# A change to a kernel

A Trainium2 kernel in Tile for eight cores. Each change is traced through the code before it is run; then its result is given, and at the end why.

## The inputs

From the reference program:

~~~python
D_MODEL = 1024
BATCH = 1
SEQ = 512
DEPTH = 1
HEAD_DIM = 64
N_Q_HEADS = 16
N_KV_HEADS = 4
GROUP = N_Q_HEADS // N_KV_HEADS
ATTN_WIDTH = N_Q_HEADS * HEAD_DIM
KV_WIDTH = N_KV_HEADS * HEAD_DIM
WINDOW = 128
BLOCK = 128
CONV_CH = D_MODEL
CONV_WIDTH = 31
D_FF = 4 * D_MODEL
N_BUCKETS = 32
MAX_DISTANCE = 128
EPS = 1e-6
NEG = -1e30
Q_END = ATTN_WIDTH
K_END = Q_END + KV_WIDTH
V_END = K_END + KV_WIDTH
GLU_END = V_END + 2 * CONV_CH
IN_WIDTH = GLU_END + 2 * D_MODEL
kernel_name = "hybrid_swa_sink_conformer_gated_block"
_drawn_inputs = setup_float32
def setup_float32(seed: int = 0) -> dict:
    key = jax.random.key(0)
    ks = jax.random.split(key, 20)
    f32 = jnp.float32
    def nrm(k, shape, scale):
        return jax.random.normal(k, shape, f32) * scale
    L = DEPTH
    return {
        "x": nrm(ks[0], (BATCH, SEQ, D_MODEL), 1.0),
        "norm_mix_g": 1.0 + nrm(ks[1], (L, D_MODEL), 0.02),
        "w_in": nrm(ks[2], (L, D_MODEL, IN_WIDTH), D_MODEL ** -0.5),
        "q_norm_g": 1.0 + nrm(ks[3], (L, HEAD_DIM), 0.02),
        "k_norm_g": 1.0 + nrm(ks[4], (L, HEAD_DIM), 0.02),
        "attn_sinks": nrm(ks[5], (L, N_Q_HEADS), 0.5),
        "rel_bias": nrm(ks[6], (N_BUCKETS, N_Q_HEADS), 0.5),
        "w_attn_o": nrm(ks[7], (L, ATTN_WIDTH, D_MODEL), ATTN_WIDTH ** -0.5),
        "w_dw": nrm(ks[8], (L, CONV_WIDTH, CONV_CH), CONV_WIDTH ** -0.5),
        "b_dw": nrm(ks[9], (L, CONV_CH), 0.02),
        "conv_ln_g": 1.0 + nrm(ks[10], (L, CONV_CH), 0.02),
        "conv_ln_b": nrm(ks[11], (L, CONV_CH), 0.02),
        "w_conv_out": nrm(ks[12], (L, CONV_CH, D_MODEL), CONV_CH ** -0.5),
        "w_out": nrm(ks[13], (L, D_MODEL, D_MODEL), D_MODEL ** -0.5),
        "norm_mlp_g": 1.0 + nrm(ks[14], (L, D_MODEL), 0.02),
        "w_ff1": nrm(ks[15], (L, D_MODEL, D_FF), D_MODEL ** -0.5),
        "w_ff2": nrm(ks[16], (L, D_FF, D_MODEL), D_FF ** -0.5),
    }
def setup_float32(seed=0):
    import zlib
    import numpy as np
    out = dict(_drawn_inputs(seed))
    spreads = {}
    factors = {'norm_mix_g': 6.096,
     'q_norm_g': 8.0,
     'k_norm_g': 8.0,
     'attn_sinks': 41.795,
     'b_dw': 14.329,
     'conv_ln_g': 29.256,
     'conv_ln_b': 28.194,
     'norm_mlp_g': 8.787}
    for name, (base, spread) in spreads.items():
        noise = np.random.default_rng([zlib.crc32(name.encode()), seed]).standard_normal(out[name].shape)
        drawn = base * np.exp(spread * noise) if base else spread * noise
        out[name] = __import__('jax').numpy.asarray(drawn.astype(out[name].dtype))
    for name, factor in factors.items():
        out[name] = (out[name] * factor).astype(out[name].dtype)
    return out
def setup_inputs():
    return {k: jnp.asarray(v).astype(jnp.bfloat16) for k, v in setup_float32(0).items()}
~~~

## The kernel

This version passes the check below. Lines that stand in the diff are not repeated here, as marked.

~~~python
import numpy as np
import ml_dtypes
import concourse.bass as bass
from concourse import mybir
from concourse.libnrt import (
    TRN2_NUM_CORES_PER_NODE,
    PhysicalAddress,
    get_dma_mask_from_physical,
    logical_to_physical_core_id,
)
BF = mybir.dt.bfloat16
F32 = mybir.dt.float32
ALU = mybir.AluOpType
ACTF = mybir.ActivationFunctionType
AX = mybir.AxisListType
NEG = -1e30
EPS = 1e-6
def input_shard_spec():
    ax = ("core_a", "core_b", "hbm")
    return {
        "attn_sinks": (None, ax),
        "rel_bias": (None, ax),
        "w_attn_o": (None, None, "hbm"),
        "w_dw": (None, None, ax),
        "b_dw": (None, ax),
        "conv_ln_g": (None, ax),
        "conv_ln_b": (None, ax),
        "w_conv_out": (None, None, "hbm"),
        "w_out": (None, "hbm", None),
        "w_ff1": (None, None, "hbm"),
        "w_ff2": (None, None, "hbm"),
    }
def _bucket(n):
    if n < 16:
        return n
    v = 16 + int(np.float32(np.log(np.float32(n) / np.float32(16))) / np.float32(np.log(8.0)) * np.float32(16))
    return min(v, 31)
def _constants():
    c = np.zeros((32, 272), np.float32)
    for i in range(128):
        c[_bucket(127 - i), i] = 1.0
    for q in range(4):
        for e in range(36):
            if 0 <= 30 - e + q <= 30:
                c[30 - e + q, 128 + 36 * q + e] = 1.0
    return c.astype(ml_dtypes.bfloat16)
def kernel(tc, ins, outs):
    nc = tc.nc
    out = outs[0]
    GROUPS = [list(range(8))]
    PE, V, S, G, SY = nc.tensor, nc.vector, nc.scalar, nc.gpsimd, nc.sync
    cst_d = nc.inline_tensor(_constants(), name="cst_tab")
    scr = nc.dram_tensor("bias_scr", [2, 384], BF)
    pid = nc.partition_id()
    tv = G.snap(G.partition_id() // 2)
    fg = G.snap(G.partition_id() % 2 * 4)
    SW = tc.sbuf_pool(name="sbuf", bufs=1)
    PS = tc.psum_pool(name="psum", bufs=1)
    with SW as P, PS as Q, tc.manual_schedule():
        def sb(name, shape, dt=BF, tag=None):
            return P.tile(shape, dt, name=name, tag=tag or name)
# ... lines 62 to 90 stand in the diff
            return a.rearrange("(k p) n -> p k n", p=128)
        wao = sb("wao", [128, 8, 512])
        wco = sb("wco", [128, 8, 512])
        wou = sb("wou", [128, 4, 1024])
        w1 = sb("w1", [128, 8, 2048])
        w2 = [sb(f"w2{j}", [128, 16, 512]) for j in range(2)]
        w2v = rows(ins["w_ff2"][0])
        fh = pid % 2
        queue = []
# ... lines 100 to 108 stand in the diff
        for c0, c1 in ((0, 768), (768, 1536), (1536, 2048)):
            for k in range(8):
                later((c1 - c0) / 1280, w1[:, k, c0:c1], rows(ins["w_ff1"][0])[:, k, c0:c1])
        for j in range(2):
            i = 0
            for n in [1, 2] * 5 + [1]:
                later(0.4 * n, w2[j][:, i:i + n, :], lambda j=j, i=i, n=n: w2v[:, bass.ds((fh if j == 0 else (1 - fh)) * 16 + i, n), :])
                i += n
        budget = [-0.5]
        flow = [True]
# ... lines 119 to 125 stand in the diff
                d = SY.dma_start(out=o, in_=i() if callable(i) else i)
                tc.add_manual_dep(d.ins, ins_.ins.name, mybir.DependencyInfo(mybir.DependencyClass.Sync, mybir.DependencyReason.DATA), reason="pace")
        def mm(o, **kw):
            r = PE.matmul(o, **kw)
            n = 1
            for x in o.shape[1:]:
# ... lines 132 to 160 stand in the diff
            V.tensor_reduce(dlt[:], ident[:].rearrange("a (q c) -> a c q", q=4), axis=AX.X, op=ALU.add)
# ... lines 162 to 250 stand in the diff
        rH = sb("rH", [128, 8, 128])
        rG = sb("rG", [128, 4, 256])
        rS = sb("rS", [128, 8, 8], F32)
        rX = sb("rX", [128, 8, 128])
        rM = sb("rM", [128, 16, 128])
        rF = sb("rF", [128, 4, 1024])
        with tc.collective(replica_groups=GROUPS, shared_outs=[rO[:], rH[:], rG[:], rS[:], rX[:], rM[:], rF[:]], sems=10) as cc:
            sG, sS, sH, sO, sX0, sX1, sM0, sM1, sF0, sF1 = cc.sems
            def arms():
                for arm in tc.SwitchCoreId([mybir.EngineType.Pool], n=TRN2_NUM_CORES_PER_NODE):
                    base = arm.logical - arm.logical % 8
                    r = arm.logical % 8
                    phys = lambda q: logical_to_physical_core_id(base + q, arm.node_id_4, trn_type="TRN2")
                    def send(dst_ap, src_ap, sem, q):
                        dst = phys(q)
                        pa = PhysicalAddress.from_phys(dst)
                        cc.remote_dma(dst_ap, src_ap, remote_sem=sem, pid=pa.pnc, routing_id=pa.rid,
                                      dma_engine_mask=get_dma_mask_from_physical(arm.pa.phys, dst))
# ... lines 269 to 335 stand in the diff
            es = sb("es", [128, 8], F32)
# ... lines 337 to 343 stand in the diff
                    qv = qz[:, h, b * 128:(b + 1) * 128]
                    if b == 0:
                        mm(o[:, 0:128], lhsT=ident[:], rhs=negt[:], start=True, stop=True)
                        mm(o[:, 128:256], lhsT=flip[:], rhs=bias[:, h, 128:256], start=True, stop=False)
                        mm(o[:, 128:256], lhsT=qv, rhs=kn[:, 0:128], start=False, stop=True)
                    else:
                        mm(o[:, :], lhsT=flip[:], rhs=bias[:, h, :], start=True, stop=False)
                        mm(o[:, :], lhsT=qv, rhs=kn[:, (b - 1) * 128:(b + 1) * 128], start=False, stop=True)
            def smax(h):
                hb = slice(4 * h, 4 * h + 4)
                for i in range(2):
                    V.tensor_reduce(mx[:, 4 * h + 2 * i:4 * h + 2 * i + 2], sc[h][i][:], axis=AX.X, op=ALU.max)
                V.tensor_scalar(ngm[:, hb], mx[:, hb], snkb[:, h:h + 1], -1.0, op0=ALU.max, op1=ALU.mult)
            def sexp(h):
                hb = slice(4 * h, 4 * h + 4)
                S.activation(es[:, hb], ngm[:, hb], ACTF.Exp, bias=snkb[:, h:h + 1])
                for b in range(4):
                    S.activation(pr[:, h, b, :], sc[h][b // 2][:, b % 2, :], ACTF.Exp, bias=ngm[:, 4 * h + b:4 * h + b + 1], accum_out=ssum[:, 4 * h + b:4 * h + b + 1])
            def snorm(h):
                hb = slice(4 * h, 4 * h + 4)
                V.tensor_tensor(rden[:, hb], ssum[:, hb], es[:, hb], op=ALU.add)
# ... lines 365 to 441 stand in the diff
            for i in range(2):
                qs = slice(2 * i, 2 * i + 2)
                rq_ = slice(2 - 2 * i, 4 - 2 * i)
                V.tensor_scalar(zz[:, qs, :], xnT[i][:], cols[:, 32:33], cols[:, 33:34], op0=ALU.mult, op1=ALU.add)
# ... lines 446 to 465 stand in the diff
                        mm(p[:, c, :], lhsT=w[:, k, c * 128:(c + 1) * 128], rhs=r[:, k, :], start=(k == 0), stop=(k == 7))
            def wo(m, cs, last=False):
                for d in range(8):
                    for c in cs:
                        mm(xp[d // 2][:, d % 2, :], lhsT=wou[:, c, d * 128:(d + 1) * 128], rhs=m[:, c, :], start=False, stop=last and d % 2 == 1 and c == cs[-1])
            m1 = sb("m1", [128, 4, 128])
            m2 = sb("m2", [128, 4, 128])
# ... lines 473 to 485 stand in the diff
            px = sb("px", [128, 8, 128], tag="px")
            for i in range(2):
                S.activation(px[:, 4 * i:4 * i + 2, :], xp[2 * i][:], ACTF.Copy, scale=0.5)
                V.tensor_scalar(px[:, 4 * i + 2:4 * i + 4, :], xp[2 * i + 1][:], 0.5, None, op0=ALU.mult)
            for r, send, incs in arms():
                send(rX[:, 0:4, :], px[:, 0:4, :], sX0, r ^ 1)
                send(rX[:, 4:8, :], px[:, 4:8, :], sX1, r ^ 1)
                cc.wait_inc(sX0, incs(r ^ 1, r), acquire=[rX[:, 0:4, :]])
                cc.wait_inc(sX1, incs(r ^ 1, r), acquire=[rX[:, 4:8, :]])
            warm(4, "b6")
            x2 = sb("x2", [128, 8, 128])
            ug = sb("ug", [128, 8, 128], tag="pT")
            for i in range(2):
                V.tensor_tensor(x2[:, 4 * i:4 * i + 4, :], px[:, 4 * i:4 * i + 4, :], rX[:, 4 * i:4 * i + 4, :], op=ALU.add)
                for d in (0, 1, 3):
                    d += 4 * i
                    V.tensor_scalar(ug[:, d, :], x2[:, d, :], cols[:, 44 + d:45 + d], None, op0=ALU.mult)
                d = 4 * i + 2
                S.activation(ug[:, d, :], x2[:, d, :], ACTF.Copy, scale=cols[:, 44 + d:45 + d])
            xsq = sb("xsq", [128, 8, 128], tag="xsq")
# ... lines 506 to 512 stand in the diff
                        mm(fp[i][:, c, :], lhsT=w1[:, k, (4 * i + c) * 128:(4 * i + c + 1) * 128], rhs=ug[:, k, :],
                                  start=(k == 0 and c == 0), stop=(k == 7 and c == 3))
            rl = [sb(f"rl{i}", [128, 4, 128], F32, tag=f"f{i % 2}") for i in range(4)]
            ff1(0, range(0, 4))
            ff1(1, range(0, 4))
            ff1(0, range(4, 8))
            ff1(1, range(4, 8))
            for i in range(2, 4):
                ff1(i, range(8))
            for i in range(4):
                S.activation(rl[i][:], fp[i][:], ACTF.Relu)
                V.tensor_tensor(hm[:, 4 * i:4 * i + 4, :], rl[i][:], rl[i][:], op=ALU.mult)
            G.tensor_copy(xw[:], x2[:, bass.ds(fg, 4), :])
            for r, send, incs in arms():
                send(rM[:, 0:8, :], hm[:, 0:8, :], sM0, r ^ 1)
# ... lines 528 to 534 stand in the diff
            V.tensor_scalar(r2[:], q_s[:], 1.0 / 1024, EPS, op0=ALU.mult, op1=ALU.add)
            V.reciprocal(r2[:], r2[:])
            xt = ps("xt", [128, 512], BF, tag="b5")
            for d in range(4):
                PE.transpose(xt[:, d * 128:(d + 1) * 128], xw[:, d, :], ident[:])
            xh = sb("xh", [128, 512])
            S.copy(xh[:], xt[:])
            ff = sb("ff", [128, 512])
            y_ps = [ps(f"y_ps{j}", [128, 256], tag=f"b{j}") for j in range(2)]
            for k in range(16):
                for j in range(2):
                    mm(y_ps[j][:], lhsT=hm[:, k, :], rhs=w2[0][:, k, j * 256:(j + 1) * 256], start=(k == 0), stop=False)
            for j in range(2):
                for k in range(16):
                    mm(y_ps[j][:], lhsT=rM[:, k, :], rhs=w2[1][:, k, j * 256:(j + 1) * 256], start=False, stop=(k == 15))
                V.scalar_tensor_tensor(ff[:, j * 256:(j + 1) * 256], y_ps[j][:], r2[:], xh[:, j * 256:(j + 1) * 256], op0=ALU.mult, op1=ALU.add)
            for r, send, incs in arms():
                for j, s in ((0, sF0), (1, sF1)):
                    c0 = (r % 2) * 512 + j * 256
                    send(rF[:, r // 2, c0:c0 + 256], ff[:, j * 256:(j + 1) * 256], s, 0)
                if r == 0:
                    for j, s in ((0, sF0), (1, sF1)):
                        cc.wait_inc(s, sum(incs(q, 0) for q in range(8)), acquire=[rF[:, :, f * 512 + j * 256:f * 512 + j * 256 + 256] for f in range(2)])
            with tc.If(pid == 0):
                ov = out[0].rearrange("(t p) c -> p t c", p=128)
# ... lines 560 to 563 stand in the diff
~~~

## The check

Each version is built for the chip and then run in the instruction-level simulator with its race detector on. The run must end, and the outputs must be finite and agree with the reference within bounds. A version can fail by a data race, a semaphore race, a deadlock, NaN or inf, wrong values, a read of memory that it has not written, or a refusal by the build. The simulator fills memory that was never written with NaN and refuses most reads of bytes that still belong to an earlier tile. Tile gives a tile its slot at its first write; tiles of one tag take their slots in the order in which the code first writes them, while other ready work may be reordered; a deadlock over slots is found when the kernel is built.

## Change 1, to the kernel above

~~~diff
--- before.py
+++ after.py
@@ -62,29 +62,39 @@
         def ps(name, shape, dt=F32, tag=None):
             return Q.tile(shape, dt, name=name, tag=tag or name)
         LNX, XTH = "natural_log_exp_and_others", "exp_and_others"
-        S.preload_act_table_set(LNX)
         xs = sb("xs", [128, 4, 1024])
         st = sb("st", [42, 128])
         st2 = sb("st2", [10, 128])
-        for t in range(4):
-            (SY if t % 2 == 0 else S).dma_start(out=xs[:, t, :], in_=ins["x"][0, t * 128:(t + 1) * 128, :])
         cst = sb("cst", [32, 272])
         relb = sb("relb", [32, 2])
         snk = sb("snk", [1, 2])
         brow = sb("brow", [1, 128])
-        SY.dma_start(out=st[0:31, :], in_=ins["w_dw"][0])
-        SY.dma_start(out=st[34:42, :], in_=ins["norm_mix_g"][0].rearrange("(k p) -> k p", p=128))
+        ones = sb("ones", [128, 128])
+        wz = sb("wz", [128, 512])
+        V.memset(wz[:], 0.0)
+        V.memset(ones[:], 1.0)
+        ident = sb("ident", [128, 128])
+        for t in range(4):
+            (SY if t % 2 == 0 else S).dma_start(out=xs[:, t, :], in_=ins["x"][0, t * 128:(t + 1) * 128, :])
         S.dma_start(out=cst[:], in_=cst_d[:, :])
-        S.dma_start(out=brow[:], in_=ins["b_dw"][:, :])
+        S.preload_act_table_set(LNX)
+        G.dma_start(out=st[34:42, :], in_=ins["norm_mix_g"][0].rearrange("(k p) -> k p", p=128))
+        G.dma_start(out=st[0:31, :], in_=ins["w_dw"][0])
         G.dma_start(out=st[31:32, :], in_=ins["b_dw"][:, :])
         G.dma_start(out=st[32:33, :], in_=ins["conv_ln_g"][:, :])
         G.dma_start(out=st[33:34, :], in_=ins["conv_ln_b"][:, :])
         wi = sb("wi", [128, 8, 768])
         wv = ins["w_in"][0].rearrange("(k p) n -> p k n", p=128)
         kvh = pid // 2
-        for c0, w, off in ((256, 128, pid * 128), (384, 64, kvh * 64 + 1024), (448, 64, kvh * 64 + 1280),
-                           (128, 128, pid * 128 + 2560), (0, 128, pid * 128 + 1536)):
+        for c0, w, off in ((128, 128, pid * 128 + 2560), (0, 128, pid * 128 + 1536),
+                           (256, 128, pid * 128), (384, 64, kvh * 64 + 1024), (448, 64, kvh * 64 + 1280)):
             SY.dma_start(out=wi[:, :, c0:c0 + w], in_=wv[:, :, bass.ds(off, w)])
+        SY.dma_start(out=relb[:], in_=ins["rel_bias"][:, :])
+        SY.dma_start(out=snk[:], in_=ins["attn_sinks"][:, :])
+        SY.dma_start(out=brow[:], in_=ins["b_dw"][:, :])
+        SY.dma_start(out=st2[0:1, :].rearrange("p (h d) -> p h d", h=2), in_=ins["q_norm_g"][:, :].unsqueeze(1).broadcast_to([1, 2, 64]))
+        SY.dma_start(out=st2[1:2, :].rearrange("p (h d) -> p h d", h=2), in_=ins["k_norm_g"][:, :].unsqueeze(1).broadcast_to([1, 2, 64]))
+        SY.dma_start(out=st2[2:10, :], in_=ins["norm_mlp_g"][0].rearrange("(k p) -> k p", p=128))
         for c0, w, off in ((512, 128, pid * 128 + 3584), (640, 128, pid * 128 + 4608)):
             SY.dma_start(out=wi[:, :, c0:c0 + w], in_=wv[:, :, bass.ds(off, w)])
         def rows(a):
@@ -100,9 +110,9 @@
         def later(cost, o, i):
             queue.append((cost, o, i))
         for k in range(8):
+            later(0.4, wco[:, k, :], rows(ins["w_conv_out"][0])[:, k, :])
+        for k in range(8):
             later(0.4, wao[:, k, :], rows(ins["w_attn_o"][0])[:, k, :])
-        for k in range(8):
-            later(0.4, wco[:, k, :], rows(ins["w_conv_out"][0])[:, k, :])
         for k in range(8):
             h = slice(k % 2 * 512, k % 2 * 512 + 512)
             later(0.4, wou[:, k // 2, h], rows(ins["w_out"][0])[:, k // 2, h])
@@ -119,7 +129,7 @@
         def pump(ins_, dt):
             if not flow[0]:
                 return
-            budget[0] += dt * 1.05
+            budget[0] += dt * 1.3
             while queue and budget[0] >= queue[0][0]:
                 c, o, i = queue.pop(0)
                 budget[0] -= c
@@ -132,29 +142,19 @@
                 n *= x
             pump(r, n * 0.26 / 512)
             return r
-        wz = sb("wz", [128, 512])
-        V.memset(wz[:], 0.0)
-        ones = sb("ones", [128, 128])
-        V.memset(ones[:], 1.0)
         epst = sb("epst", [128, 1], F32)
         V.memset(epst[:], EPS)
+        onesf = sb("onesf", [128, 128], F32)
+        V.memset(onesf[:], 1.0)
         negt = sb("negt", [128, 128])
-        V.memset(negt[:], NEG)
         rv = sb("rv", [2, 384])
-        V.memset(rv[:], NEG)
         hp = sb("hp", [128, 4, 128])
-        ident = sb("ident", [128, 128])
         qz = sb("qz", [128, 2, 512])
-        V.memset(qz[64:128, 0, :], 0.0)
-        V.memset(qz[0:64, 1, :], 0.0)
         G.affine_select(out=ident[:], in_=ones[:], pattern=[[-1, 128]], compare_op=ALU.is_equal, fill=0.0, base=0, channel_multiplier=1)
-        G.dma_start(out=relb[:], in_=ins["rel_bias"][:, :])
-        G.dma_start(out=snk[:], in_=ins["attn_sinks"][:, :])
-        G.dma_start(out=st2[0:1, :].rearrange("p (h d) -> p h d", h=2), in_=ins["q_norm_g"][:, :].unsqueeze(1).broadcast_to([1, 2, 64]))
-        G.dma_start(out=st2[1:2, :].rearrange("p (h d) -> p h d", h=2), in_=ins["k_norm_g"][:, :].unsqueeze(1).broadcast_to([1, 2, 64]))
-        G.dma_start(out=st2[2:10, :], in_=ins["norm_mlp_g"][0].rearrange("(k p) -> k p", p=128))
         flip = sb("flip", [128, 128])
         G.affine_select(out=flip[:], in_=ones[:], pattern=[[1, 128]], compare_op=ALU.is_equal, fill=0.0, base=-127, channel_multiplier=1)
+        mhalf = sb("mhalf", [128, 4], F32)
+        G.memset(mhalf[:], -0.5)
         dlt = sb("dlt", [128, 32])
         psel = sb("psel", [128, 4])
         with nc.allow_low_precision("one-hot sums"):
@@ -162,89 +162,73 @@
             V.tensor_reduce(psel[:], ident[:].rearrange("a (q c) -> a q c", q=4), axis=AX.X, op=ALU.add)
         sh = sb("sh", [128, 4, 136])
         V.memset(sh[:, :, 0:8], 0.0)
+        V.memset(negt[:], NEG)
+        V.memset(rv[:], NEG)
+        V.memset(qz[64:128, 0, :], 0.0)
+        V.memset(qz[0:64, 1, :], 0.0)
         wc = [0]
         def warm(n, bank, src=None):
             d = ps(f"wm{bank}{n}", [128, 512], tag=bank)
             for _ in range(n):
                 PE.matmul(d[:], lhsT=wz[:, 0:128] if src is None else src[:, 0:128], rhs=wz[:] if src is None else src, start=True, stop=True)
-        warm(14, "b7")
+        warm(6, "b7")
         def rsqrt(o, i, tmp, **kw):
             S.activation(tmp, i, ACTF.Ln, bias=epst[:], **kw)
             S.activation(o, tmp, ACTF.Exp, scale=-0.5)
-        us = sb("us", [128, 4, 1024], tag="A")
         uT = sb("uT", [128, 8, 512])
         junk = sb("junk", [128, 1024], tag="px")
         junk2 = sb("junk2", [128, 1024], tag="xsq")
         ssq = sb("ssq", [128, 4], F32)
         rst = sb("rst", [128, 4], F32)
+        rst2 = sb("rst2", [128, 4], F32)
         rtm = sb("rtm", [128, 4], F32)
         tpd = [ps(f"tpd{i}", [128, 2, 512], BF, tag=f"b{i}") for i in range(4)]
         def ssqa(t):
             S.activation(junk[:], xs[:, t, :], ACTF.Square, scale=1.0 / 32, accum_out=ssq[:, t:t + 1])
         def ssqv(t):
             V.scalar_tensor_tensor(junk2[:], xs[:, t, :], 1.0 / 1024, xs[:, t, :], op0=ALU.mult, op1=ALU.mult, accum_out=ssq[:, t:t + 1])
-        def rs(t):
-            rsqrt(rst[:, t:t + 1], ssq[:, t:t + 1], rtm[:, t:t + 1])
-        def usc(t):
-            V.tensor_scalar(us[:, t, :], xs[:, t, :], rst[:, t:t + 1], None, op0=ALU.mult)
         def tr(t):
             for d in range(8):
-                PE.transpose(tpd[d // 2][:, d % 2, t * 128:(t + 1) * 128], us[:, t, d * 128:(d + 1) * 128], ident[:])
+                PE.transpose(tpd[d // 2][:, d % 2, t * 128:(t + 1) * 128], xs[:, t, d * 128:(d + 1) * 128], ident[:])
         cols = sb("cols", [128, 64], F32)
-        cps = ps("cps", [128, 64], BF, tag="b4")
+        cps = ps("cps", [128, 42], tag="b4")
         vps = ps("vps", [128, 4, 36], tag="b5")
         vtap = sb("vtap", [128, 4, 36])
         wt = sb("wt", [128, 4, 36, 32])
-        rb_ps = ps("rb_ps", [128, 512], tag="b5")
         snkb = sb("snkb", [128, 2], F32)
         brow4 = sb("brow4", [1, 4, 4, 32])
-        def tstep(t):
-            tr(t)
-            if t == 0:
-                for g in range(4):
-                    for q in range(4):
-                        PE.matmul(vps[32 * q:32 * q + 32, g, :], lhsT=st[0:31, g * 32:g * 32 + 32], rhs=cst[0:31, 128 + 36 * q:164 + 36 * q], start=True, stop=True)
-            if t == 1:
-                PE.matmul(rb_ps[0:2, 0:128], lhsT=relb[:], rhs=cst[:, 0:128], start=True, stop=True)
-                PE.matmul(rb_ps[:, 128:130], lhsT=ones[0:1, :], rhs=snk[:], start=True, stop=True)
-                warm(1, "b7")
-                PE.transpose(cps[:, 0:42], st[:], ident[0:42, 0:42])
-                PE.transpose(cps[:, 42:52], st2[:], ident[0:10, 0:10])
         ssqa(0)
         ssqv(1)
-        rs(0)
-        usc(0)
-        tstep(0)
-        rs(1)
-        usc(1)
-        tstep(1)
         ssqa(2)
         ssqv(3)
-        rs(2)
-        usc(2)
-        tstep(2)
-        rs(3)
-        usc(3)
-        tstep(3)
+        tr(0)
+        tr(1)
+        PE.matmul(cps[:], lhsT=st[:], rhs=ident[0:42, 0:42], start=True, stop=True)
+        for g in range(4):
+            for q in range(4):
+                PE.matmul(vps[32 * q:32 * q + 32, g, :], lhsT=st[0:31, g * 32:g * 32 + 32], rhs=cst[0:31, 128 + 36 * q:164 + 36 * q], start=True, stop=True)
+        tr(2)
+        tr(3)
+        warm(3, "b7")
+        V.tensor_copy(cols[:, 0:42], cps[:])
         V.tensor_scalar(vtap[:], vps[:], 0.5, None, op0=ALU.mult)
         for g in range(4):
             G.tensor_tensor(wt[:, g, :, :], vtap[:, g, :].unsqueeze(2).broadcast_to([128, 36, 32]), dlt[:].unsqueeze(1).broadcast_to([128, 36, 32]), op=ALU.mult)
-        V.tensor_copy(cols[:, 0:52], cps[:, 0:52])
-        for d in (0, 2, 1, 3, 4, 5, 6, 7):
+        KO = (0, 2, 1, 3, 4, 6, 5, 7)
+        for d in KO:
             g1 = cols[:, 34 + d:35 + d]
             if d in (0, 1, 4, 5, 7):
                 V.tensor_scalar(uT[:, d, :], tpd[d // 2][:, d % 2, :], g1, None, op0=ALU.mult)
             else:
                 S.activation(uT[:, d, :], tpd[d // 2][:, d % 2, :], ACTF.Copy, scale=g1)
-        V.tensor_scalar(cols[:, 32:34], cols[:, 32:34], 0.5, None, op0=ALU.mult)
-        V.tensor_scalar(cols[:, 42:43], cols[:, 42:43], 0.125, None, op0=ALU.mult)
-        V.tensor_copy(rv[:, 128:256], rb_ps[0:2, 0:128])
-        V.tensor_copy(snkb[:], rb_ps[:, 128:130])
-        V.tensor_copy(brow4[:], brow[:].rearrange("o (g c) -> o g c", g=4).unsqueeze(2).broadcast_to([1, 4, 4, 32]))
-        G.dma_start(out=scr[:, :], in_=rv[:])
-        bias = sb("bias", [128, 2, 256])
-        for h in range(2):
-            G.dma_start(out=bias[:, h, :], in_=bass.AP(tensor=scr, offset=h * 384, ap=[[1, 128], [1, 256]]))
+        rsqrt(rst[:], ssq[:], rtm[:])
+        S.activation(rst2[:], rtm[:], ACTF.Exp, scale=-1.0)
+        S.preload_act_table_set(XTH)
+        dg = sb("dg", [128, 4, 128], F32, tag="f2")
+        for t in range(4):
+            V.tensor_scalar(dg[:, t, :], ident[:], rst[:, t:t + 1], None, op0=ALU.mult)
+        rB_ps = ps("rB_ps", [128, 4, 128], tag="b3")
+        rB = sb("rB", [128, 512], F32, tag="A")
         xo = sb("xo", [128, 1, 1024])
         G.tensor_copy(xo[:], xs[:, bass.ds(tv, 1), :])
         rO = sb("rO", [128, 8, 128])
@@ -269,67 +253,101 @@
                     def incs(frm, to):
                         return bin(get_dma_mask_from_physical(phys(frm), phys(to))).count("1")
                     yield r, send, incs
-            KO = (0, 2, 1, 3, 4, 5, 6, 7)
-            qkv = [ps(f"qkv{i}", [128, 2, 256], tag=f"b{6 + i}") for i in range(2)]
+            g_ps = ps("g_ps", [128, 512], tag="b6")
+            a_ps = ps("a_ps", [128, 512], tag="b7")
+            for n, k in enumerate(KO):
+                mm(g_ps[:], lhsT=wi[:, k, 128:256], rhs=uT[:, k, :], start=(n == 0), stop=(n == 7))
+            for t in range(4):
+                PE.matmul(rB_ps[:, t, :], lhsT=onesf[:], rhs=dg[:, t, :], start=True, stop=True)
+            V.tensor_copy(rB[:], rB_ps[:].rearrange("p t m -> p (t m)"))
+            for n, k in enumerate(KO):
+                mm(a_ps[:], lhsT=wi[:, k, 0:128], rhs=uT[:, k, :], start=(n == 0), stop=(n == 7))
+            tg = sb("tg", [128, 512], F32, tag="f0")
+            gr = sb("gr", [128, 512], F32, tag="f3")
+            ar = sb("ar", [128, 512], F32, tag="f1")
+            V.tensor_tensor(gr[:], g_ps[:], rB[:], op=ALU.mult)
+            S.activation(tg[:], gr[:], ACTF.Tanh, scale=0.5)
+            S.preload_act_table_set(LNX)
+            V.tensor_tensor(ar[:], a_ps[:], rB[:], op=ALU.mult)
+            V.scalar_tensor_tensor(hp[:], tg[:].rearrange("c (m q) -> c q m", q=4), 1.0, ar[:].rearrange("c (m q) -> c q m", q=4), op0=ALU.add, op1=ALU.mult)
+            qkv = [ps(f"qkv{i}", [128, 2, 256], tag=f"b{4 + i}") for i in range(2)]
             qss = sb("qss", [128, 4, 3], F32)
             rq = sb("rq", [128, 4, 3], F32)
             qkn = sb("qkn", [128, 4, 4, 64])
             vv = sb("vv", [128, 4, 64])
-            for n, k in enumerate(KO):
-                for b in range(4):
-                    mm(qkv[b // 2][:, b % 2, :], lhsT=uT[:, k, b * 128:(b + 1) * 128], rhs=wi[:, k, 256:512], start=(n == 0 and b % 2 == 0), stop=(n == 7 and b % 2 == 1))
-            for i in range(2):
-                bs = slice(2 * i, 2 * i + 2)
-                sq = sb(f"sq{i}", [128, 2, 3, 64], F32, tag=f"f{1 + i}")
-                pv = qkv[i][:, :, 0:192].rearrange("p b (h d) -> p b h d", d=64)
-                S.activation(sq[:], pv, ACTF.Square, scale=0.125)
-                V.tensor_reduce(qss[:, bs, :], sq[:], axis=AX.X, op=ALU.add)
-                rqv = rq[:, bs, :].rearrange("p b h -> p (b h)")
-                rsqrt(rqv, qss[:, bs, :].rearrange("p b h -> p (b h)"), rqv)
-                V.tensor_tensor(qkn[:, bs, 0:2, :], pv[:, :, 0:2, :], rq[:, bs, 0:2].unsqueeze(3).broadcast_to([128, 2, 2, 64]), op=ALU.mult)
-                V.tensor_tensor(qkn[:, bs, 2:4, :], pv[:, :, 2:3, :].broadcast_to([128, 2, 2, 64]), rq[:, bs, 2:3].unsqueeze(3).broadcast_to([128, 2, 2, 64]), op=ALU.mult)
-            S.preload_act_table_set(XTH)
-            g_ps = ps("g_ps", [128, 512], tag="b4")
-            a_ps = ps("a_ps", [128, 512], tag="b5")
-            for k in range(8):
-                mm(g_ps[:], lhsT=wi[:, k, 128:256], rhs=uT[:, k, :], start=(k == 0), stop=(k == 7))
-            qT = ps("qT", [128, 512], BF, tag="b0")
-            kT = ps("kT", [128, 512], BF, tag="b1")
-            kn = sb("kn", [128, 512])
-            def amm(ks):
-                for k in ks:
-                    mm(a_ps[:], lhsT=wi[:, k, 0:128], rhs=uT[:, k, :], start=(k == 0), stop=(k == 7))
-            def tqk(bs):
-                for b in bs:
-                    PE.transpose(qT[:, b * 128:(b + 1) * 128], qkn[:, b, 0:2, :].rearrange("p h d -> p (h d)"), ident[:])
-                    PE.transpose(kT[:, b * 128:(b + 1) * 128], qkn[:, b, 2:4, :].rearrange("p h d -> p (h d)"), ident[:])
-            tqk((0, 1))
-            amm(range(0, 5))
-            tqk((2, 3))
-            amm(range(5, 8))
-            tg = sb("tg", [128, 512], F32, tag="f0")
-            S.activation(qz[0:64, 0, :], qT[0:64, :], ACTF.Copy, scale=cols[0:64, 42:43])
-            S.activation(tg[:], g_ps[:], ACTF.Tanh, scale=0.5)
-            V.tensor_scalar(kn[:], kT[:], cols[:, 43:44], None, op0=ALU.mult)
-            V.tensor_scalar(qz[64:128, 1, :], qT[64:128, :], cols[64:128, 42:43], None, op0=ALU.mult)
-            for i in range(2):
-                S.copy(vv[:, 2 * i:2 * i + 2, :], qkv[i][:, :, 192:256])
-            S.preload_act_table_set(LNX)
-            V.scalar_tensor_tensor(hp[:], tg[:].rearrange("c (m q) -> c q m", q=4), 1.0, a_ps[:].rearrange("c (m q) -> c q m", q=4), op0=ALU.add, op1=ALU.mult)
-            g2 = [ps(f"g2_ps{i}", [128, 512], tag=("b4", "b2")[i]) for i in range(2)]
-            def gate(i, k0, k1):
-                for k in range(k0, k1):
-                    mm(g2[i][:], lhsT=wi[:, k, 512 + 128 * i:640 + 128 * i], rhs=uT[:, k, :], start=(k == 0), stop=(k == 7))
-            c_ps = ps("c_ps", [128, 4, 128], tag="b5")
-            def conv(g):
-                mm(c_ps[:, g, :], lhsT=brow4[:, g, :, :].rearrange("o q c -> o (q c)"), rhs=ones[0:1, :], start=True, stop=False)
-                for z in range(9):
-                    mm(c_ps[:, g, :], lhsT=wt[:, g, 4 * z:4 * z + 4, :].rearrange("a e c -> a (e c)"), rhs=sh[:, g, 8 - z:136 - z], start=False, stop=(z == 8))
+            rb_ps = ps("rb_ps", [128, 512], tag="b2")
+            def small():
+                PE.matmul(rb_ps[0:2, 0:128], lhsT=relb[:], rhs=cst[:, 0:128], start=True, stop=True)
+                PE.matmul(rb_ps[:, 128:130], lhsT=ones[0:1, :], rhs=snk[:], start=True, stop=True)
+                PE.matmul(rb_ps[:, 192:202], lhsT=st2[:], rhs=ident[0:10, 0:10], start=True, stop=True)
             shp = [ps(f"shp{i}", [128, 2, 128], tag=f"b{i}") for i in range(2)]
             def perm():
                 for g in range(4):
                     for q in range(4):
                         mm(shp[g // 2][32 * q:32 * q + 32, g % 2, :], lhsT=ident[:, 32 * g:32 * g + 32], rhs=hp[:, q, :], start=True, stop=True)
+            def qkvmm(ns):
+                for n in ns:
+                    k = KO[n]
+                    for b in range(4):
+                        mm(qkv[b // 2][:, b % 2, :], lhsT=uT[:, k, b * 128:(b + 1) * 128], rhs=wi[:, k, 256:512], start=(n == 0 and b % 2 == 0), stop=(n == 7 and b % 2 == 1))
+            qkvmm(range(0, 3))
+            small()
+            qkvmm(range(3, 5))
+            perm()
+            qkvmm(range(5, 8))
+            V.tensor_copy(rv[:, 128:256], rb_ps[0:2, 0:128])
+            V.tensor_copy(snkb[:], rb_ps[:, 128:130])
+            V.tensor_copy(cols[:, 42:52], rb_ps[:, 192:202])
+            SY.dma_start(out=scr[:, :], in_=rv[:])
+            bias = sb("bias", [128, 2, 256])
+            for h in range(2):
+                SY.dma_start(out=bias[:, h, :], in_=bass.AP(tensor=scr, offset=h * 384, ap=[[1, 128], [1, 256]]))
+            V.tensor_copy(brow4[:], brow[:].rearrange("o (g c) -> o g c", g=4).unsqueeze(2).broadcast_to([1, 4, 4, 32]))
+            V.tensor_copy(sh[:, 0:2, 8:136], shp[0][:])
+            S.copy(sh[:, 2:4, 8:136], shp[1][:])
+            V.tensor_scalar(cols[:, 32:34], cols[:, 32:34], 0.5, None, op0=ALU.mult)
+            V.tensor_scalar(cols[:, 42:43], cols[:, 42:43], 0.125, None, op0=ALU.mult)
+            cp = [ps(f"c_ps{i}", [128, 2, 128], tag=f"b{2 + i}") for i in range(2)]
+            cb = sb("cb", [128, 4, 128])
+            csq = sb("csq", [128, 4, 128], tag="px")
+            def conv(g):
+                o = cp[g // 2][:, g % 2, :]
+                mm(o, lhsT=brow4[:, g, :, :].rearrange("o q c -> o (q c)"), rhs=ones[0:1, :], start=True, stop=False)
+                for z in range(9):
+                    mm(o, lhsT=wt[:, g, 4 * z:4 * z + 4, :].rearrange("a e c -> a (e c)"), rhs=sh[:, g, 8 - z:136 - z], start=False, stop=(z == 8))
+            for g in range(4):
+                conv(g)
+            sq = [sb(f"sq{i}", [128, 2, 3, 64], F32, tag=f"f{2 + i}") for i in range(2)]
+            pv = [qkv[i][:, :, 0:192].rearrange("p b (h d) -> p b h d", d=64) for i in range(2)]
+            for i in range(2):
+                S.activation(sq[i][:], pv[i], ACTF.Square, scale=0.125)
+            for i in range(2):
+                bs = slice(2 * i, 2 * i + 2)
+                V.tensor_reduce(qss[:, bs, :], sq[i][:], axis=AX.X, op=ALU.add)
+                V.tensor_tensor(qss[:, bs, :], qss[:, bs, :], rst2[:, bs].unsqueeze(2).broadcast_to([128, 2, 3]), op=ALU.mult)
+                rqv = rq[:, bs, :].rearrange("p b h -> p (b h)")
+                rsqrt(rqv, qss[:, bs, :].rearrange("p b h -> p (b h)"), rqv)
+            S.preload_act_table_set(XTH)
+            for i in range(2):
+                bs = slice(2 * i, 2 * i + 2)
+                V.tensor_tensor(rq[:, bs, :], rq[:, bs, :], rst[:, bs].unsqueeze(2).broadcast_to([128, 2, 3]), op=ALU.mult)
+                V.tensor_tensor(qkn[:, bs, 0:2, :], pv[i][:, :, 0:2, :], rq[:, bs, 0:2].unsqueeze(3).broadcast_to([128, 2, 2, 64]), op=ALU.mult)
+                V.tensor_tensor(qkn[:, bs, 2:4, :], pv[i][:, :, 2:3, :].broadcast_to([128, 2, 2, 64]), rq[:, bs, 2:3].unsqueeze(3).broadcast_to([128, 2, 2, 64]), op=ALU.mult)
+            for i in range(2):
+                S.copy(cb[:, 2 * i:2 * i + 2, :], cp[i][:])
+                S.activation(csq[:, 2 * i:2 * i + 2, :], cp[i][:], ACTF.Square)
+            qT = ps("qT", [128, 512], BF, tag="b6")
+            kT = ps("kT", [128, 512], BF, tag="b7")
+            kn = sb("kn", [128, 512])
+            for b in range(4):
+                PE.transpose(qT[:, b * 128:(b + 1) * 128], qkn[:, b, 0:2, :].rearrange("p h d -> p (h d)"), ident[:])
+                PE.transpose(kT[:, b * 128:(b + 1) * 128], qkn[:, b, 2:4, :].rearrange("p h d -> p (h d)"), ident[:])
+            S.activation(qz[0:64, 0, :], qT[0:64, :], ACTF.Copy, scale=cols[0:64, 42:43])
+            V.tensor_scalar(kn[:], kT[:], cols[:, 43:44], None, op0=ALU.mult)
+            g2 = [ps(f"g2_ps{i}", [128, 512], tag=("b2", "b3")[i]) for i in range(2)]
+            def gate(i, k0, k1):
+                for k in range(k0, k1):
+                    mm(g2[i][:], lhsT=wi[:, k, 512 + 128 * i:640 + 128 * i], rhs=uT[:, k, :], start=(k == 0), stop=(k == 7))
             mx = sb("mx", [128, 8], F32)
             ngm = sb("ngm", [128, 8], F32)
             ssum = sb("ssum", [128, 8], F32)
@@ -337,7 +355,7 @@
             rden = sb("rden", [128, 8], F32)
             pr = sb("pr", [128, 2, 4, 256])
             pT = sb("pT", [128, 2, 8, 128])
-            sc = [[ps(f"sc{h}{i}", [128, 2, 256], tag=f"b{2 + 4 * h + i}") for i in range(2)] for h in range(2)]
+            sc = [[ps(f"sc{h}{i}", [128, 2, 256], tag=f"b{4 + 2 * h + i}") for i in range(2)] for h in range(2)]
             def scores(h):
                 for b in range(4):
                     o = sc[h][b // 2][:, b % 2, :]
@@ -365,77 +383,51 @@
                 V.reciprocal(rden[:, hb], rden[:, hb])
                 for b in range(4):
                     V.tensor_scalar(pr[:, h, b, :], pr[:, h, b, :], rden[:, 4 * h + b:4 * h + b + 1], None, op0=ALU.mult)
-            tq = [ps(f"tq{h}", [128, 8, 128], BF, tag=f"b{h}") for h in range(2)]
+            tq = [ps(f"tq{h}", [128, 8, 128], BF, tag=f"b{4 + 2 * h}") for h in range(2)]
             def ptrans(h):
                 for b in range(4):
                     for i in range(2):
                         if b == 0 and i == 0:
                             continue
                         PE.transpose(tq[h][:, 2 * b + i, :], pr[:, h, b, i * 128:(i + 1) * 128], ident[:])
-            scores(0)
-            perm()
-            V.tensor_copy(sh[:, 0:2, 8:136], shp[0][:])
-            S.copy(sh[:, 2:4, 8:136], shp[1][:])
-            smax(0)
-            sexp(0)
-            scores(1)
-            smax(1)
-            for g in range(4):
-                conv(g)
-            cb = sb("cb", [128, 4, 128])
-            csq = sb("csq", [128, 4, 128], tag="px")
-            S.copy(cb[:], c_ps[:])
-            V.tensor_tensor(csq[:], cb[:], cb[:], op=ALU.mult)
-            sexp(1)
-            gate(0, 0, 1)
-            s_ps = ps("s_ps", [128, 2, 4], tag="b3")
+            s_ps = ps("s_ps", [128, 2, 4], tag="b0")
             for i, t in ((0, cb), (1, csq)):
                 for g in range(4):
                     mm(s_ps[:, i, :], lhsT=t[:, g, :], rhs=psel[:], start=(g == 0), stop=(g == 3))
-            ct = ps("ct", [128, 4, 128], BF, tag="b5")
+            ct = ps("ct", [128, 4, 128], BF, tag="b1")
             for g in range(4):
                 PE.transpose(ct[:, g, :], cb[:, g, :], ident[:])
             sst = sb("sst", [128, 8], F32)
             cts = sb("cts", [128, 4, 128], tag="xsq")
             V.tensor_scalar(sst[:], s_ps[:].rearrange("p s q -> p (s q)"), 1.0 / 1024, None, op0=ALU.mult)
-            snorm(0)
-            V.tensor_copy(cts[:], ct[:])
-            ptrans(0)
-            V.tensor_copy(pT[:, 0, 1:8, :], tq[0][:, 1:8, :])
-            snorm(1)
             nS = cc.remote_dma_broadcast_einops(rS[:], sst[:], remote_sem=sS, repeat="R p f -> S p R f")
             cc.wait_inc(sS, nS, acquire=[rS[:]])
-            gate(0, 1, 6)
-            ptrans(1)
-            S.copy(pT[:, 1, 1:8, :], tq[1][:, 1:8, :])
-            o_ps = [ps(f"o_ps{i}", [128, 2, 128], tag=f"b{6 + i}") for i in range(2)]
-            def pv_mm(h):
-                for b in range(4):
-                    idx = [(2 * b + i, b - 1 + i) for i in range(2) if not (b == 0 and i == 0)]
-                    for n, (sl, kb) in enumerate(idx):
-                        mm(o_ps[b // 2][h * 64:(h + 1) * 64, b % 2, :], lhsT=vv[:, kb, :], rhs=pT[:, h, sl, :], start=(n == 0), stop=(n == len(idx) - 1))
+            scores(0)
+            V.tensor_scalar(qz[64:128, 1, :], qT[64:128, :], cols[64:128, 42:43], None, op0=ALU.mult)
+            gate(0, 0, 3)
+            smax(0)
+            sexp(0)
+            scores(1)
+            for i in range(2):
+                bs = slice(2 * i, 2 * i + 2)
+                V.tensor_tensor(vv[:, bs, :], qkv[i][:, :, 192:256], rst[:, bs].unsqueeze(2).broadcast_to([128, 2, 64]), op=ALU.mult)
+            V.tensor_copy(cts[:], ct[:])
             tot = sb("tot", [128, 2, 4], F32)
             V.tensor_reduce(tot[:].rearrange("p s q -> p (s q)"), rS[:].rearrange("p r f -> p f r"), axis=AX.X, op=ALU.add)
             va = sb("va", [128, 4], F32)
             V.tensor_tensor(va[:], tot[:, 0, :], tot[:, 0, :], op=ALU.mult)
             V.tensor_tensor(va[:], tot[:, 1, :], va[:], op=ALU.subtract)
-            V.tensor_scalar(va[:], va[:], 0.0, None, op0=ALU.max)
-            rsqrt(va[:], va[:], va[:])
-            S.preload_act_table_set(XTH)
-            pv_mm(0)
-            gate(0, 6, 8)
-            pv_mm(1)
-            oT = sb("oT", [128, 4, 2, 128])
-            gate(1, 0, 4)
+            V.tensor_scalar(va[:], va[:], 0.0, EPS, op0=ALU.max, op1=ALU.add)
+            G.tensor_tensor(va[:], va[:], mhalf[:], op=ALU.pow)
+            smax(1)
+            sexp(1)
+            gate(0, 3, 8)
             xn = sb("xn", [128, 4, 128])
-            xnT = [ps(f"xnT{i}", [128, 2, 128], BF, tag=f"b{(3, 5)[i]}") for i in range(2)]
+            xnT = [ps(f"xnT{i}", [128, 2, 128], BF, tag=f"b{i}") for i in range(2)]
             for q in range(4):
                 V.tensor_scalar(xn[:, q, :].rearrange("m (g c) -> m g c", g=4), cts[:, :, 32 * q:32 * q + 32], tot[:, 0, q:q + 1], va[:, q:q + 1], op0=ALU.subtract, op1=ALU.mult)
                 PE.transpose(xnT[q // 2][:, q % 2, :], xn[:, q, :], ident[:])
-            gate(1, 4, 8)
-            S.copy(oT[:, 0:2, :, :], o_ps[0][:].unsqueeze(2).broadcast_to([128, 2, 2, 128]))
-            V.tensor_copy(oT[:, 2:4, :, :], o_ps[1][:].unsqueeze(2).broadcast_to([128, 2, 2, 128]))
-            nO = cc.remote_dma_broadcast_einops(rO[:], oT[:].rearrange("p t d f -> p (t d) f"), remote_sem=sO, rearrange="R p S f -> S p R f")
+            gate(1, 0, 3)
             zz = sb("zz", [128, 4, 128], F32, tag="f2")
             th = sb("th", [128, 4, 128], F32, tag="f3")
             hT = sb("hT", [128, 4, 2, 128])
@@ -446,20 +438,44 @@
                 S.activation(th[:, rq_, :], xnT[1 - i][:], ACTF.Tanh, scale=cols[:, 32:33], bias=cols[:, 33:34])
             V.scalar_tensor_tensor(hT[:, :, 0, :].rearrange("c t (m q) -> c t m q", q=4), th[:].rearrange("c q (t m) -> c t m q", t=4), 1.0, zz[:].rearrange("c q (t m) -> c t m q", t=4), op0=ALU.add, op1=ALU.mult)
             V.tensor_copy(hT[:, :, 1, :], hT[:, :, 0, :])
+            flow[0] = True
             nH = cc.remote_dma_broadcast_einops(rH[:], hT[:].rearrange("p t d f -> p (t d) f"), remote_sem=sH, rearrange="R p S f -> S p R f")
+            snorm(0)
+            ptrans(0)
+            V.tensor_copy(pT[:, 0, 1:8, :], tq[0][:, 1:8, :])
+            snorm(1)
+            gate(1, 3, 5)
+            ptrans(1)
+            V.tensor_copy(pT[:, 1, 1:4, :], tq[1][:, 1:4, :])
+            S.copy(pT[:, 1, 4:8, :], tq[1][:, 4:8, :])
+            o_ps = [ps(f"o_ps{i}", [128, 2, 128], tag=f"b{i}") for i in range(2)]
+            def pv_mm(h):
+                for b in range(4):
+                    idx = [(2 * b + i, b - 1 + i) for i in range(2) if not (b == 0 and i == 0)]
+                    for n, (sl, kb) in enumerate(idx):
+                        mm(o_ps[b // 2][h * 64:(h + 1) * 64, b % 2, :], lhsT=vv[:, kb, :], rhs=pT[:, h, sl, :], start=(n == 0), stop=(n == len(idx) - 1))
+            pv_mm(0)
+            gate(1, 5, 8)
+            pv_mm(1)
+            oT = sb("oT", [128, 4, 2, 128])
+            S.copy(oT[:, 0:2, :, :], o_ps[0][:].unsqueeze(2).broadcast_to([128, 2, 2, 128]))
+            V.tensor_copy(oT[:, 2:4, :, :], o_ps[1][:].unsqueeze(2).broadcast_to([128, 2, 2, 128]))
+            nO = cc.remote_dma_broadcast_einops(rO[:], oT[:].rearrange("p t d f -> p (t d) f"), remote_sem=sO, rearrange="R p S f -> S p R f")
             sg = sb("sg", [128, 4, 256])
-            for i in range(2):
-                S.activation(sg[:, :, i * 128:(i + 1) * 128], g2[i][:].rearrange("p (t f) -> p t f", t=4), ACTF.Tanh, scale=0.5)
+            gg = [sb(f"gg{i}", [128, 512], F32, tag=f"f{i}") for i in range(2)]
+            for i in range(2):
+                V.tensor_tensor(gg[i][:], g2[i][:], rB[:], op=ALU.mult)
+                S.activation(sg[:, :, i * 128:(i + 1) * 128], gg[i][:].rearrange("p (t f) -> p t f", t=4), ACTF.Tanh, scale=0.5)
             for r, send, incs in arms():
                 for t in range(4):
                     send(rG[:, r % 4, :], sg[:, t, :], sG, 2 * t + r // 4)
+            cc.wait_inc(sH, nH, acquire=[rH[:]])
             cc.wait_inc(sO, nO, acquire=[rO[:]])
-            cc.wait_inc(sH, nH, acquire=[rH[:]])
             for r, send, incs in arms():
                 cc.wait_inc(sG, sum(incs(r % 2 * 4 + q, r) for q in range(4)), acquire=[rG[:]])
             co_ps = ps("co_ps", [128, 4, 128], tag="b7")
             ao_ps = ps("ao_ps", [128, 4, 128], tag="b6")
-            xp = [ps(f"xp{i}", [128, 2, 128], tag=f"b{(0, 1, 5, 3)[i]}") for i in range(4)]
+            xp = [ps(f"xp{i}", [128, 2, 128], tag=f"b{(4, 5, 0, 1)[i]}") for i in range(4)]
             def colproj(w, r, p):
                 for c in range(4):
                     for k in range(8):
@@ -473,13 +489,13 @@
             mg = sb("mg", [128, 4, 128])
             for d in range(8):
                 mm(xp[d // 2][:, d % 2, :], lhsT=xo[:, 0, d * 128:(d + 1) * 128], rhs=ident[:], start=(d % 2 == 0), stop=False)
+            colproj(wco, rH, co_ps)
+            V.scalar_tensor_tensor(m2[:], rG[:, :, 128:256], 1.0, co_ps[:], op0=ALU.add, op1=ALU.mult)
+            warm(3, "b2")
             colproj(wao, rO, ao_ps)
-            warm(3, "b4")
-            colproj(wco, rH, co_ps)
-            V.scalar_tensor_tensor(m1[:], rG[:, :, 0:128], 1.0, ao_ps[:], op0=ALU.add, op1=ALU.mult)
             for c in range(2):
                 cs = slice(2 * c, 2 * c + 2)
-                V.scalar_tensor_tensor(m2[:, cs, :], rG[:, cs, 128:256], 1.0, co_ps[:, cs, :], op0=ALU.add, op1=ALU.mult)
+                V.scalar_tensor_tensor(m1[:, cs, :], rG[:, cs, 0:128], 1.0, ao_ps[:, cs, :], op0=ALU.add, op1=ALU.mult)
                 V.tensor_tensor(mg[:, cs, :], m1[:, cs, :], m2[:, cs, :], op=ALU.add)
             wo(mg, (0, 1))
             wo(mg, (2, 3), True)
@@ -506,7 +522,7 @@
             xw = sb("xw", [128, 4, 128])
             S.activation(xsq[:], x2[:], ACTF.Square)
             hm = sb("hm", [128, 16, 128], tag="pr")
-            fp = [ps(f"f_ps{i}", [128, 4, 128], tag=f"b{(4, 2, 7, 6)[i]}") for i in range(4)]
+            fp = [ps(f"f_ps{i}", [128, 4, 128], tag=f"b{(2, 3, 7, 6)[i]}") for i in range(4)]
             def ff1(i, ks, cs=range(4)):
                 for c in cs:
                     for k in ks:
@@ -528,7 +544,7 @@
                 send(rM[:, 8:16, :], hm[:, 8:16, :], sM1, r ^ 1)
                 cc.wait_inc(sM0, incs(r ^ 1, r), acquire=[rM[:, 0:8, :]])
                 cc.wait_inc(sM1, incs(r ^ 1, r), acquire=[rM[:, 8:16, :]])
-            q_s = ps("q_s", [128, 1], tag="b3")
+            q_s = ps("q_s", [128, 1], tag="b4")
             for d in range(8):
                 mm(q_s[:], lhsT=xsq[:, d, :], rhs=ones[:, 0:1], start=(d == 0), stop=(d == 7))
             r2 = sb("r2", [128, 1], F32)
@@ -560,4 +576,4 @@
                 for j in range(2):
                     for f in range(2):
                         c0 = f * 512 + j * 256
-                        SY.dma_start(out=ov[:, :, c0:c0 + 256], in_=rF[:, :, c0:c0 + 256])
+                        (SY if f == 0 else S).dma_start(out=ov[:, :, c0:c0 + 256], in_=rF[:, :, c0:c0 + 256])
~~~

### Trace

1. Hunk by hunk.
   - Load section: `ones`, `wz`, `ident` move up. Several loads change queue between SY, S and G. The `wi` column loads are reordered.
   - `later` queue: `wco` goes before `wao`. The pace is 1.3.
   - Constants: new `onesf`, `mhalf`; memsets move.
   - Norm: `us` is gone and raw `xs` is transposed. New `rst2`, `dg` (tag f2), `rB_ps` (b3), `rB` (tag A). `cps` becomes F32 [128, 42] on b4.
   - Mixer: `g_ps` b6, `a_ps` b7, `qkv` b4/b5, `rb_ps` b2, `shp` b0/b1, `c_ps` b2/b3, `qT`/`kT` b6/b7, `g2` b2/b3, `sc` at `b{4 + 2 * h + i}`, `tq` b4/b6, `s_ps` b0, `ct` b1, `xnT` b0/b1, `o_ps` b0/b1. `vv` is now written after `scores(1)`.
   - Tail: `xp` b4, b5, b0, b1; `f_ps` b2, b3, b7, b6; `q_s` b4. The sH wait precedes the sO wait. Output DMAs are split over SY and S.

2. Is every byte of `st`, `st2`, `relb`, `snk`, `brow` loaded before use? `st` rows 0:31, 31, 32, 33 and 34:42 come from G DMAs, so all 42 rows are filled. `st2` rows 0, 1 and 2:10 come from SY. `relb`, `snk` and `brow` come from SY ahead of `small()` and `brow4`. `ident` is declared early and written by `G.affine_select` from `ones`, which `V.memset(ones[:], 1.0)` fills. All have writers.

3. Does dropping `us` keep the arithmetic? `uT` is now x times gain, without the row factor.
   - `dg[:, t, :]` is `ident` times `rst[:, t]`. A ones matmul makes `rB[p, 128t+m] = rst[m, t]`, which scales `g_ps`, `a_ps` and `g2`, whose free axis is tokens.
   - For q and k, `rst2 = exp(-ln(ssq+eps))` is rst squared and scales `qss`; then `rq` is multiplied by `rst`. `vv` is multiplied by `rst`.
   - Block b has tokens 128b+m, matching column b of `rst`. The algebra agrees. Both `onesf` and `dg` are F32.

4. Are the activation functions under a loaded set? LNX covers Ln and Exp. XTH is loaded before Tanh on `gr`, LNX again before the second `rsqrt`, then XTH. The old Ln for `va` is replaced by `G.tensor_tensor(va[:], va[:], mhalf[:], op=ALU.pow)`, with both operands in SBUF, so the PSUM ban on GpSimd is not touched. The Trainium skill does not say more on pow there. `mhalf` is filled by `G.memset`.

5. SBUF tags.
   - f2: `dg`, `sq0`, `zz`. `dg` is last read by the `rB_ps` matmuls, ahead of `sq0`.
   - f3: `gr`, `sq1`, `th`. f0: `tg`, `gg0`, `rl0`, `rl2`. f1: `ar`, `gg1`, `rl1`, `rl3`.
   - px: `junk`, `csq`, `px`. xsq: `junk2`, `cts`, `xsq`.
   - In each case the last reader is issued before the next first write. `rB` alone holds A.

6. PSUM accumulation bits: does a `start` clear a group still open? In `cp`, channel group 0 ends at z=8 before group 1 starts in the same bank. `rB_ps`, `rb_ps`, `shp` and `cps` hold single-matmul groups, so a cleared bit loses nothing. The Trainium skill's PSUM page says `first_mm` clears bits and not data. `qkv` starts each bank once, at n=0 with b even.

7. PSUM tags, in first-write order.
   - b0: `tpd0`, `shp0`, `s_ps`, `xnT0`, `o_ps0`, `xp2`, `y_ps0`. `shp0` is read by `sh`, `s_ps` by `sst`, `xnT0` by `zz`/`th`, `o_ps0` by `oT`, each before the successor.
   - b2: `tpd2`, `rb_ps`, `c_ps0`, `g2_ps0`, the warm tile, `f_ps0`. The three copies of `rb_ps` precede `conv`; `cb` and `csq` precede `gate`.
   - b3: `tpd3`, `rB_ps`, `c_ps1`, `g2_ps1`, `f_ps1`. `V.tensor_copy(rB[:], ...)` precedes `conv(2)`.
   - b6: `g_ps`, `qT`, `sc10`, `tq1`, `ao_ps`. The second reader of `qT`, `V.tensor_scalar(qz[64:128, 1, :], qT[64:128, :], ...)`, stands before `scores(1)`.

8. b4: `cps`, `qkv0`, `sc00`. b5: `vps`, `qkv1`, `sc01`. When does `qkv0` end? Its readers are the Square into `sq`, the two `qkn` products, and `V.tensor_tensor(vv[:, bs, :], qkv[i][:, :, 192:256], ...)`. That last line stands after `scores(0)`, `smax(0)`, `sexp(0)` and `scores(1)`. `scores(0)` makes the first write of `sc00` with `mm(o[:, 0:128], lhsT=ident[:], rhs=negt[:], ...)`, so it needs the b4 slot that `qkv0` holds until `vv` has read it.

9. Does anything before `vv` on VectorE need `scores(0)`? VectorE in code order: `sst`, the `qz` half, then `smax(0)` with `V.tensor_reduce(mx[:, ...], sc[h][i][:], ...)`, then `vv`. The chain:
   - PE `scores(0)` waits for the release of `qkv0`, hence for `vv`.
   - `vv` stands behind `smax(0)` on VectorE.
   - `smax(0)` waits for `scores(0)`.

   In code order this is a closed cycle, the same on b5 with i=1: blocks 2 and 3 of `scores(0)` go to `sc01`, after `qkv1`. In the earlier version `vv` was copied from `qkv` (b6/b7) before `scores(1)` wrote those banks.

10. Can reordering undo the cycle? `vv` depends only on `qkv` and `rst`, so a scheduler free to move ready work could place it before `smax(0)`. The body, however, is under `tc.manual_schedule()`, whose name says that the written order is the order. The hand-placed `warm` and split `gate` calls rely on that too. VectorE's queue is strict FIFO according to the Trainium skill's tensor engine page, so once `smax(0)` is queued ahead, `vv` cannot pass it.

11. Remaining places, briefly.
    - `SY.dma_start(out=scr...)` waits on `rv`, which needs loads issued earlier on SY; no second cycle.
    - The `later` DMAs hang on matmuls already issued.
    - Swapping the sH and sO waits moves them only relative to each other, and both broadcasts are issued before either.
    - `flow[0] = True` changes nothing, since it begins True.
    - `xp0` on b4 follows `tq0`, which is read by `pT`.
    - Output DMAs on S write disjoint columns.

12. Weighing. The arithmetic, table sets and other tags close. The b4/b5 cycle among `scores(0)`, `smax(0)` and the late `vv` read remains; it is met at build, before any value exists. The one doubt is whether the builder moves `vv` forward. The forecast is a deadlock over the PSUM slots of b4 and b5.

Verdict before the run: it deadlocks (chance of passing: 23 in 100).

### Result

The version deadlocked.

~~~text
concourse.bass_interp.DeadlockException: Deadlock detected!
Tile sc00_523 (needed by I-548, InstMatmult from kernel.py::139) is waiting for a slot of tag 'b4' of pool 'psum' (bufs=1); all of that tag's slots are held by qkv0_341.
If the tiles on a line above must be live at the same time, raise bufs= for their tag or give some of them another tag.
Core 0, ins I-549, InstMatmult from kernel.py::139 deadlocked waiting for instruction I-548, InstMatmult from kernel.py::139 to start in instruction I-549
Core 0, ins I-550, InstMatmult from kernel.py::139 deadlocked waiting for instruction I-549, InstMatmult from kernel.py::139 to start in instruction I-550
Core 0, ins I-553, InstDMACopy from kernel.py::136 deadlocked waiting for instruction I-552, InstMatmult from kernel.py::139 to complete in instruction I-553
Core 0, ins I-554, InstMatmult from kernel.py::139 deadlocked waiting for instruction I-552, InstMatmult from kernels/tile_ow
~~~

## Trying a fix

Steps 8 and 9 found it: `sc00_523` is the first write in `scores(0)`, and `qkv0_341` holds 'b4' until the `vv` product behind `smax(0)` has read it. I-549, I-553 and I-554 only queue behind. Both halves of `vv` must precede `scores(0)`, freeing b5 too.

~~~diff
--- before.py
+++ after.py
@@ -403,4 +403,7 @@
             nS = cc.remote_dma_broadcast_einops(rS[:], sst[:], remote_sem=sS, repeat="R p f -> S p R f")
             cc.wait_inc(sS, nS, acquire=[rS[:]])
+            for i in range(2):
+                bs = slice(2 * i, 2 * i + 2)
+                V.tensor_tensor(vv[:, bs, :], qkv[i][:, :, 192:256], rst[:, bs].unsqueeze(2).broadcast_to([128, 2, 64]), op=ALU.mult)
             scores(0)
             V.tensor_scalar(qz[64:128, 1, :], qT[64:128, :], cols[64:128, 42:43], None, op0=ALU.mult)
@@ -409,7 +412,4 @@
             sexp(0)
             scores(1)
-            for i in range(2):
-                bs = slice(2 * i, 2 * i + 2)
-                V.tensor_tensor(vv[:, bs, :], qkv[i][:, :, 192:256], rst[:, bs].unsqueeze(2).broadcast_to([128, 2, 64]), op=ALU.mult)
             V.tensor_copy(cts[:], ct[:])
             tot = sb("tot", [128, 2, 4], F32)
~~~

The two products need only `qkv`, `rst` and the `vv` tile, all ready without `scores(0)`, so `qkv0` and `qkv1` are released before `sc00` and `sc01` are first written. The values and tiles stay the same, so no space total changes. The later handovers on b0 to b7 each have their readers ahead in code order. What remains is a second fault that the build hid, such as in the `pow` on GpSimd or in the new placement of loads. Chance of passing: 85 in 100.

The patched version passed the check.

The run confirms the repair and bears out steps 8 and 9; the patched version was not run on a chip. The patch cures the fault and adds no order beyond the moved read. It gives up the place of the `vv` product behind `scores(1)` in the code. "must precede `scores(0)`" says more than was shown: step 9's chain asks for `vv` ahead of `smax(0)`. A place between those two calls was not tried.

## Why change 1 failed

A slot is taken at a tile's first write, as the check's text says, and a tag with one slot hands it on only after the last reader of its tile. The repair, which moves only that reader, bears the second half out. Before change 1 `scores(0)` wrote tiles on `b2` and `b3`, away from `qkv`, so nothing in its path waited for `vv`.

On a chip. The build stops while the instructions are being ordered, so no program exists and nothing reaches a chip.

The trace in hindsight. The forecast was right. Step 9 decided it, on the slot facts of step 8. Step 10 rested partly on a guess, that `tc.manual_schedule()` keeps the written order; the result agrees, since `vv` was not moved ahead of `smax(0)`. The lists in step 7 stop early for `b6`: after `ao_ps` come `warm(4, "b6")` and `f_ps3`. The `b5` half of the cycle stays likely, since the message does not name that pair and no run tested it alone. The pass of the patched version settles the other closings of steps 2 to 7 and 11 within the check only. No second fault showed.

To carry over. When a change gives two tiles one single-slot tag under manual scheduling, find the uses of the earlier tile and check that none of them waits, through data or through the order of its engine, for anything that needs the later tile.
